# A change to a kernel

A Trainium2 kernel in raw Bass. Each change is traced through the code before it is run; then its result is given, and at the end why.

## The inputs

From the reference program:

~~~python
D_MODEL = 1024
BATCH = 1
SEQ = 512
DEPTH = 1
N_Q_HEADS = 8
N_KV_HEADS = 2
GROUP = N_Q_HEADS // N_KV_HEADS
HEAD_DIM = 64
ROT_DIM = HEAD_DIM // 4
ROPE_THETA = 500000.0
WINDOW = 128
ATTN_BLOCK = 128
ATTN_WIDTH = N_Q_HEADS * HEAD_DIM
KV_WIDTH = N_KV_HEADS * HEAD_DIM
HGRN_HEADS = 4
HGRN_KEY_DIM = 128
HGRN_VAL_DIM = 128
HGRN_KEY_WIDTH = HGRN_HEADS * HGRN_KEY_DIM
HGRN_WIDTH = HGRN_HEADS * HGRN_VAL_DIM
HGRN_CHUNK = 64
IN_SIZES = (ATTN_WIDTH, KV_WIDTH, KV_WIDTH,
            HGRN_KEY_WIDTH, HGRN_KEY_WIDTH, HGRN_WIDTH, HGRN_WIDTH,
            D_MODEL, D_MODEL)
IN_WIDTH = sum(IN_SIZES)
N_GROUPS = 4
EXPERTS_PER_GROUP = 8
N_EXPERTS = N_GROUPS * EXPERTS_PER_GROUP
TOP_K = 2
EXPERT_FF = 512
MOE_BLOCK = 128
NORM_EPS = 1e-6
CHUNK = 64
N_LEFT_CHUNKS = 8
BAND = (N_LEFT_CHUNKS + 1) * CHUNK
D_MIX = D_MODEL
D_ATTN = D_MIX // 2
N_HEADS = D_ATTN // HEAD_DIM
D_POOL = D_MIX - D_ATTN
POOL_WINDOWS = (2, 4, 8, 16)
N_POOL_GROUPS = len(POOL_WINDOWS)
def setup_inputs(seed=0):
    out = dict(first_inputs(seed))
    for name, value in second_inputs(seed + 1).items():
        if name != "x":
            out[name + "_2"] = value
    return out
def setup_inputs(seed=0):
    import zlib
    import numpy as np
    out = dict(_drawn_inputs(seed))
    spreads = {}
    factors = {'q_norm_w': 4.597,
     'k_norm_w': 7.335,
     'attn_sinks': 63.709,
     'hgrn_norm_w': 2.784,
     'b_router_group': 3.224,
     'q_norm_2': 7.971,
     'k_norm_2': 7.968}
    for name, (base, spread) in spreads.items():
        noise = np.random.default_rng([zlib.crc32(name.encode()), seed]).standard_normal(out[name].shape)
        drawn = base * np.exp(spread * noise) if base else spread * noise
        out[name] = __import__('jax').numpy.asarray(drawn.astype(out[name].dtype))
    for name, factor in factors.items():
        out[name] = (out[name] * factor).astype(out[name].dtype)
    return out
~~~

## The kernel

This version passes the check below. Parts that the changes do not touch are left out, as marked.

~~~python
from contextlib import ExitStack
import concourse.bass as bass
from concourse import mybir
ALU = mybir.AluOpType
ACT = mybir.ActivationFunctionType
AX = mybir.AxisListType
F32 = mybir.dt.float32
F32R = mybir.dt.float32r
I32 = mybir.dt.int32
U32 = mybir.dt.uint32
T, D, NB = 512, 1024, 4
EPS = 1e-6
WIN = 64
NE = 32
NP = NE // 2
GP = 2
# ... lines 17 to 30 left out
    def __init__(self, sem, by=1):
        self.sem, self.by, self.n, self.at, self.known = sem, by, 0, {}, False
# ... lines 33 to 35 left out
        assert self.known or key not in self.at, key
        self.at[key] = self.n
# ... lines 38 to 41 left out
    def __init__(self, e):
        self.e, self.past = e, {}
    def wait_ge(self, sig, key):
        v = sig.value(key)
        if self.past.get(id(sig), 0) < v:
            self.past[id(sig)] = v
            self.e.wait_ge(sig.sem, v)
# ... lines 49 to 55 left out
    def __init__(self):
        self.held = [False] * 8
        self.at = 0
        self.lo, self.hi = 0, 8
    def span(self, lo, hi):
        self.lo, self.hi, self.at = lo, hi, lo
    def take(self, n=1):
        for _ in range(16):
            b = self.at
            if b % n == 0 and b + n <= self.hi and not any(self.held[b:b + n]):
                break
            self.at = self.at + 1 if self.at + 1 < self.hi else self.lo
        else:
            raise ValueError("no bank is free")
        self.at = b + n if b + n < self.hi else self.lo
        return self.hold(b, n)
# ... lines 72 to 79 left out
class Unit:
    def __init__(self, key, src, kc, n):
        self.key, self.src, self.kc, self.n = key, src, kc, n
        self.raw = self.hi = self.lo = self.slot = self.done = self.half = self.made = self.four = None
        self.last = False
        self.raw_free, self.hl_free, self.lo_free = [], [], []
        self.hl_first = None
        self.by_halves = False
class Feed:
    def __init__(self, steps, units, first, ahead):
        self.steps, self.units, self.first, self.nh = steps, units, first, ahead
        self.split = self.taken = 0
        self.spread, self.rounded = False, False
# ... lines 93 to 99 left out
    def split_to(self, j):
        while self.split < min(j, len(self.units)):
            if self.units[self.split].four:
                u = self.first + self.split
                if self.rounded:
                    self.steps.extend([("hi", u, 1), ("lo", u, 1)])
                else:
                    self.steps.extend([("hi", u, 0), ("hi", u, 1), ("lo", u, 0), ("lo", u, 1)])
                self.split += 1
                self.rounded = False
                continue
            self.split_hi()
            self.split_lo()
# ... lines 113 to 128 left out
    def take(self, key):
        u = self.taken
        assert self.units[u].key == key, (self.units[u].key, key)
        self.split_to(u + (1 if self.spread else self.nh))
        self.taken += 1
        return self.first + u
# ... lines 135 to 140 left out
def make_plan_moe(I):
    plan = []
    for i in range(NP):
# ... lines 144 to 148 left out
        for h in range(2):
            for q in range(2):
                w = I["w_down_experts"][0, 2 * i + q].rearrange("(p k) n -> p k n", k=4)
# ... lines 152 to 162 stand in the diff
        self.key = key
        self.t3, self.b11, self.b21, self.b22 = unit(w12, "T3"), unit(w11), unit(w21), unit(w22)
        self.t2, self.t1, self.t4 = (unit(None, t) for t in ("T2", "T1", "T4"))
        self.loads = [self.t3, self.b11, self.b21, self.b22]
        self.plan = [self.t3, self.b11, self.b21, self.t2, self.t1, self.t4, self.b22]
SEVEN = ("S3", "A11", "A12", "S2", "S1", "A22", "S4")
# ... lines 169 to 180 stand in the diff
        loads.extend(q)
    for w, m in (("g", wg), ("u", wu)):
        both((pre, w, 0, 0), m, 0, 8, *FPARTS[0][0])
    for what in SETS:
        key = (pre, *what)
        if what[0] == "gu":
# ... lines 187 to 200 stand in the diff
ZS = ("za0", "za1", "zb0", "zb1")
# ... lines 202 to 216 left out
    p4 = []
    for c in range(2):
        p4.extend(units(("wo2",), I["w_out_2"][0], 0, 8, c * 512, c * 512 + 512))
    p5, l5, f5 = make_plan_ffn(I, "ffn2")
# ... lines 221 to 233 left out
def dense_steps(S, feed, key, nu, nbk, order=None):
    for ui in range(nu):
# ... lines 236 to 246 left out
def staged(S, feed, key, order, ahead):
    for ui, i in order:
        for step in ahead.get((ui, i), ()):
            S.append(step)
            if step[0] == "split":
                S.pop()
                feed.split_to(feed.taken + step[1])
        assert feed.units[feed.taken + ui].key == key and feed.split > feed.taken + ui
        S.append(("mm", key, ui, i, feed.first + feed.taken + ui))
        if ui == max(q for q, _ in order):
            S.append(("ev", key, i))
    feed.taken += 1 + max(q for q, _ in order)
def norm_steps(name, tb):
    return [("half", name, tb), ("normed", name, tb)]
def turn_steps(name, tb, b):
    return [("turn_rows", name, tb, b), ("turned", name, tb, b)]
# ... lines 263 to 271 left out
    feed.split = 1
    S.append(("norm", "n1", 1))
    split(1)
    n2, n3 = ("norm", "n1", 2), ("norm", "n1", 3)
# ... lines 276 to 279 left out
    feed = Feed(S, p1, 0, 2)
# ... lines 281 to 390 left out
        todo = [(h, lv) for h in range(4) for lv in range(8)]
# ... lines 392 to 423 left out
    feed.spread = True
    interleave(main, chain(attention(), hgrn()))
    feed.spread = False
# ... lines 427 to 441 left out
        at = S.index(("ev", ("wo", 0), i)) + 1
# ... lines 443 to 452 left out
        at = S.index(("ev", ("wo", 1), i)) + 1
# ... lines 454 to 479 left out
        for tb in blocks:
# ... lines 481 to 487 left out
        g, more = i // GP, i // GP + 1 < NP // GP
# ... lines 489 to 507 left out
    at = tail.index(next(q for q in tail if q[:2] == ("down", NP - 1)))
    home = {(0, 0): 4, (0, 1): 5, (1, 0): 0, (1, 1): 1, (2, 0): 6, (2, 1): 7, (3, 0): 2, (3, 1): 3}
    u, key = feed.first, ("ffn1", "g", 0, 0)
# ... lines 511 to 514 left out
    own = len(S)
# ... lines 516 to 525 left out
    S.extend(turn_steps("ffn1", 0, 4))
# ... lines 527 to 534 left out
    feed.split = 2
    done = tail[at:n] + [q for q in S[own:] if q[0] in ("down_part", "back", "added")]
# ... lines 537 to 539 left out
    key = (pre, "g", 0, 0)
# ... lines 541 to 543 left out
        for ui, i in [(1, b)] + rest:
# ... lines 545 to 547 left out
                S.extend([("ev", key, a), ("ev", key, b)] + turn_steps(pre, d, 4))
# ... lines 549 to 553 left out
        feed.taken = 2
    else:
        staged(S, feed, key, [(0, a), (0, b), (1, a), (1, b)] + rest,
               {(0, b): turn_steps(pre, c, 4), (1, a): turn_steps(pre, d, 6), (1, c): [("split", 3)]})
def schedule_ffn(S, feed, pre, order, name):
    first_gate_ffn(S, feed, pre, order)
    key = (pre, "u", 0, 0)
    for ui in range(2):
# ... lines 562 to 570 left out
    def turns(p, cut, blocks):
        return [("turn_hidden", pre, p, cut, tb, 6 + tb % 2) for tb in blocks]
    def gates(w, at):
        return [(w, pre, *at, t) for t in range(2)]
    past = None
    for what in SETS:
        behind = {j: [] for j in range(7)}
# ... lines 578 to 581 left out
        if what[0] == "gu":
            p, cut = what[1:]
            own = {1: ("R1",), 2: ("sg",), 3: ("R2", "R0"), 4: ("C22",), 5: ("C21", "sgb", "hb")}
# ... lines 585 to 587 left out
            if (p, cut) == (0, 1):
                behind[0].extend([("sum", pre, "x", "S1"), ("sum", pre, "x", "S2")])
# ... lines 590 to 596 stand in the diff
        else:
            p = what[1]
            behind[0].extend([("sum", pre, p, "S1"), ("sum", pre, p, "S2")])
# ... lines 600 to 656 stand in the diff
    def wo_steps(tb):
# ... lines 658 to 661 left out
                    S.extend({(0, 0): [("turn_rows", "ffn2", 3, 4)], (0, 1): norm_steps("ffn2", 1) + [("turned", "ffn2", 3, 4)],
                              (1, 0): [("turn_rows", "ffn2", 2, 6), ("hi", u, 0), ("hi", u, 1)],
                              (1, 1): [("lo", u, 0), ("lo", u, 1), ("turned", "ffn2", 2, 6), ("half", "ffn2", 0)]}[c, half])
# ... lines 665 to 754 left out
        S.extend(norm_steps("ffn2", 3))
# ... lines 756 to 758 left out
        S.extend(norm_steps("ffn2", 2))
# ... lines 760 to 764 left out
    next_feed.split = 2
def program(nc, I, out):
# ... lines 767 to 769 left out
    KB = 1024
    ring = base
    arena = base + 64 * KB
    def at(name, off, shape, dt=F32):
        n = 4
        for s in shape[1:]:
            n *= s
        o = arena + int(off * KB)
        assert o % 32 == 0 and o + n <= end, (name, off, n, end - arena)
        return nc.alloc_sbuf_tensor_at(name, shape, dt, offset=o)
    with ctx:
# ... lines 781 to 785 left out
        PS = ctx.enter_context(nc.psum_tensor("PS", [128, 8, 512], F32))
        raw = [nc.alloc_sbuf_tensor_at(f"raw{i}", [128, 2048], F32, offset=ring + i * 8 * KB) for i in range(4)]
        hi = [nc.alloc_sbuf_tensor_at(f"hi{i}", [128, 2048], F32R, offset=ring + (4 + i) * 8 * KB) for i in range(2)]
        lo = [nc.alloc_sbuf_tensor_at(f"lo{i}", [128, 2048], F32R, offset=ring + (6 + i) * 8 * KB) for i in range(2)]
        rawr = [nc.alloc_sbuf_tensor_at(f"rawr{i}", [128, 2048], F32R, offset=ring + i * 8 * KB) for i in range(4)]
# ... lines 791 to 799 left out
        x_sb = at("x_sb", 0, [128, NB, D])
# ... lines 801 to 900 left out
        rows = {n: at(f"row_{n}", o, [128, D]) for n, o in (("n1", 88), ("ffn1", 92), ("n2", 104), ("ffn2", 108))}
# ... lines 902 to 908 stand in the diff
        X11, X12, X21, X22 = ([x[:, 4 * k:4 * k + 4, 256 * r:256 * r + 256] for x in (fxh, fxl)] for r, k in ((0, 0), (0, 1), (1, 0), (1, 1)))
        LB = [[at(f"LB{i}{w}", 108 + 8 * i + 4 * q, [128, 4, 256], F32R)[:, :, :] for q, w in enumerate("hl")] for i in range(3)]
        HF8 = at("HF8", 88, [128, 8, T])
        S3f = at("S3f", 104, [128, 4, 256])
        FROM = {"S3": S3f[:, :, :], "S2": HF8[:, 0:4, 0:256], "S1": HF8[:, 0:4, 256:512], "S4": HF8[:, 4:8, 0:256], "A11": HF8[:, 0:4, 0:256],
# ... lines 914 to 916 left out
        SGT = [at(f"SGT{t}", 132 + 2 * t, [128, 512]) for t in range(2)]
        RA = [at(f"RA{t}", 136 + 2 * t, [128, 512]) for t in range(2)]
        RB = [at(f"RB{t}", (140, 20)[t], [128, 512]) for t in range(2)]
        xs2 = at("xs2", 32, [128, NB, D])
        xh2, xl2 = at("xh2", 48, [128, 8, T], F32R), at("xl2", 64, [128, 8, T], F32R)
# ... lines 922 to 936 left out
        ot = at("ot", 32, [128, NB, D])
        d_ident, d_first, d_const, d_late, d_out = (sig("d_" + n, 16) for n in ("ident", "first", "const", "late", "out"))
# ... lines 939 to 944 left out
        p_norm, a_norm, v_norm = sig("p_turned"), sig("a_norm"), sig("v_norm")
        a_hi, v_lo = sig("a_rounded"), sig("v_rest")
        p_mm, a_ev, v_ev = sig("p_product"), sig("a_evicted"), sig("v_evicted")
# ... lines 948 to 950 left out
        a_sum, v_sum = sig("a_sum"), sig("v_sum")
        d_T = {w: sig("d_" + w, 16) for w in ("T1", "T2", "T3", "T4")}
        p_m2, a_m2, v_m2, g_m2 = sig("p_mix2"), sig("a_mix2"), sig("v_mix2"), sig("g_mix2")
        class Moe:
            def __init__(self, n, loop):
                self.loop = loop
                self.w = [sig(f"{n}d_w{i}", 16) for i in range(NU)] if loop else d_w
                self.p, self.a, self.v = sig(n + "p_moe"), sig(n + "a_moe"), sig(n + "v_moe")
        p1, p2, p3, p4, p5, l3, l5, fours = make_plan(I)
        U = p1 + p2 + p3 + p4 + p5
        first_moe, first3 = len(p1), len(p1) + len(p2)
        first4 = first3 + len(p3)
        first5 = first4 + len(p4)
        def split_events(u):
            return [(a_hi, u), (v_lo, u)]
        def raw_done(q):
# ... lines 967 to 969 left out
            if q is f.t3:
                return split_events(U.index(f.t2)) + [(d_T["T4"], f.key)]
            return split_events(U.index({f.b11: f.t1, f.b21: f.t4, f.b22: f.b22}[q]))
# ... lines 973 to 979 stand in the diff
                k = next(j for j, x in enumerate(free) if x[1] is not raw5 or q.four)
                _, q.raw, q.raw_free = free.pop(k)
# ... lines 982 to 988 stand in the diff
                if u.src is None:
                    u.raw = {"T2": u.four.t3, "T1": u.four.b11, "T4": u.four.b21}[u.made].raw
        def raw_ends(loads):
            return [raw_done([q for q in loads if q.raw is raw[r]][-1]) for r in range(4)]
        def place(first, n, raws, his, los, at_raw, at_hl):
            for j in range(n):
                u = U[first + j]
                r, h = j % len(raws), j % len(his)
                u.raw, u.hi, u.lo = raws[r], his[h], los[h]
                u.raw_free = at_raw[r] if j < len(raws) else split_events(first + j - len(raws))
                u.hl_free = at_hl[h] if j < len(his) else [U[first + j - len(his)].done]
# ... lines 1000 to 1003 left out
        for group, first, n in ((p1, 0, len(p1)), (p2, first_moe, len(p2)), (p3, first3, len(p3)), (p5, first5, len(p5))):
            for j in range(n):
# ... lines 1006 to 1017 stand in the diff
        for j, u in enumerate(p4):
# ... lines 1019 to 1033 left out
        r2 = [[[u.done for u in p2 if u.slot == i][-1]] for i in range(NU)]
# ... lines 1035 to 1044 stand in the diff
            u.slot = (moe_raw + [raw5]).index(u.raw)
        before, experts, experts_again, after = [], [], [], []
# ... lines 1047 to 1054 left out
        n, done = schedule_opening(joint, feed3, experts_tail)
# ... lines 1056 to 1064 left out
        halved = {q[1] for steps in (before, joint, after) for q in steps if q[0] == "lo" and q[2:] == (0,) and not U[q[1]].made}
# ... lines 1066 to 1074 stand in the diff
                port.wait_ge(d_x[tb], 0)
            elif name == "ffn1":
                port.wait_ge(main.v, ("x", NP - 1, tb, c))
# ... lines 1078 to 1084 stand in the diff
            port.wait_ge(a_norm, (name, "h", tb, k // 4))
            port.wait_ge(v_norm, (name, "l", tb, k // 4))
        def operand(key):
            n = key[0]
            if n in ("ba", "bh"):
                xh, xl = (aTh, aTl) if n == "ba" else (hTh, hTl)
                def ready(port, k, i):
                    port.wait_ge(a_hg, ("aT" if n == "ba" else "hTh", k))
                    port.wait_ge(v_hg, ("aTl" if n == "ba" else "hTl", k))
                return xh, xl, False, ready
            if n == "wo":
                def ready(port, k, i):
                    port.wait_ge(v_ev, ("mT", k))
                return mTh, mTl, True, ready
# ... lines 1099 to 1108 stand in the diff
        def left_ready(port, key, j):
            if key[1] == "s":
                port.wait_ge(v_sum, (SEVEN[j] + "l", key[0], key[2]))
# ... lines 1112 to 1125 left out
        def sp_program(sp):
# ... lines 1127 to 1155 left out
            for q in l3 + p4 + l5:
                for s, k in q.raw_free:
                    sp.wait_ge(s, k)
# ... lines 1159 to 1170 stand in the diff
            e = sp.e
            for j, q in enumerate(p2):
# ... lines 1173 to 1175 left out
                dst = q.raw[:, 0:q.kc * q.n].rearrange("p (k n) -> p k n", k=q.kc)
                e.dma_start(dst, q.src).then_inc(*again.w[q.slot](u))
        def pool_program(pool):
# ... lines 1179 to 1203 left out
            pool.wait_ge(p_mm, (("ffn1", "g", 0, 0), 1, 3))
            for w, name in enumerate(("q_norm_2", "k_norm_2")):
                for h in range(2):
# ... lines 1207 to 1229 stand in the diff
                    if nxt == 1:
                        first_sum(f)
                    pool.wait_ge(v_lo, U.index(f.t3))
                    onto(f.t3, f.b11.src, "T2", f)
                elif j == 1:
                    pool.wait_ge(v_lo, U.index(f.b11))
                    onto(f.b11, f.t3.src, "T1", f)
# ... lines 1237 to 1247 stand in the diff
                if name in todo:
# ... lines 1249 to 1334 left out
        def pe_program(pe):
# ... lines 1336 to 1356 left out
            def turn_hidden(n, p, cut, tb, b):
                if (p, cut) == (0, 0):
                    src = sg4[tb]
                    pe.wait_ge(v_ev, ((n, "u", 0, 0), tb))
                else:
                    src = (SGT + RB)[tb]
                    pe.wait_ge(v_ev, (("ht", "hb")[tb // 2], n, p, cut, tb % 2))
                taken(b)
# ... lines 1365 to 1374 stand in the diff
                def bank_ready(t):
# ... lines 1376 to 1379 left out
                    elif key[1] == "s":
                        pe.wait_ge(v_sum, ("x", key[0], key[2], PAST[j], t))
                    elif j == 6:
                        pe.wait_ge(v_ev, ("C22", *at_set(key), t))
# ... lines 1384 to 1392 stand in the diff
                    pe.wait_ge(a_hi, (u, 0))
# ... lines 1394 to 1401 left out
                    for t in range(2):
                        part(t, 1, xh, h)
                        part(t, 1, xl, h)
                        pe.wait_ge(v_lo, u)
# ... lines 1406 to 1412 stand in the diff
                        pe.wait_ge(a_hi, u)
# ... lines 1414 to 1417 left out
                        part(t, 1, xh, l)
# ... lines 1419 to 1425 stand in the diff
                    elif j == 2:
# ... lines 1427 to 1429 left out
            def mm(key, ui, i, u, a=0, b=None):
# ... lines 1431 to 1712 left out
        def act_program(act):
            e = act.e
            def rounded(u, part=None):
# ... lines 1716 to 1722 left out
                for s, k in q.hl_first if part == 0 and q.hl_first else q.hl_free:
# ... lines 1724 to 1736 stand in the diff
            rooted = normed
            def turned(name, tb, b):
# ... lines 1739 to 1745 left out
            def turn_hidden(n, p, cut, tb, b):
                w = FPARTS[p][cut][1] - FPARTS[p][cut][0]
# ... lines 1748 to 1757 stand in the diff
                else:
# ... lines 1759 to 1765 stand in the diff
                else:
                    for tb in ((2, 3) if w == "A22" else (0, 1)):
                        act.wait_ge(a_ev, ("hT", n, p, 0 if w == "A11" else 1, tb))
# ... lines 1769 to 1775 left out
                else:
                    h = LEFT_H[j][0]
                    if j in (2, 4, 5, 6):
# ... lines 1779 to 1785 stand in the diff
            def R1(n, p, cut, t):
# ... lines 1787 to 2000 left out
# ... lines 2001 to 2007 stand in the diff
                    e.activation(s2[0][:, i, :], src[:, i, :], ACT.Square).then_inc(*a_m2(("sq", w, i)))
# ... lines 2009 to 2106 left out
        def dve_program(dve):
# ... lines 2108 to 2144 left out
            def turned(name, tb, b):
                _, th, tl, _ = NORMS[name]
                k, t = (slice(0, 4), slice(4, 8)), slice(tb * 128, tb * 128 + 128)
                for h in range(2):
# ... lines 2149 to 2167 stand in the diff
                else:
# ... lines 2169 to 2175 stand in the diff
                    dve.wait_ge(v_sum, ("S1", n, p))
                    e.scalar_tensor_tensor(out=a11, in0=a21, scalar=-1.0, in1=a11, op0=ALU.mult, op1=ALU.subtract).then_inc(*done)
                else:
                    dve.wait_ge(v_sum, ("S2", n, p))
                    e.scalar_tensor_tensor(out=a12, in0=a12, scalar=-1.0, in1=a11, op0=ALU.mult, op1=ALU.subtract).then_inc(*done)
# ... lines 2181 to 2187 stand in the diff
                dve.wait_ge(p_mm, ((n, "gu", p, cut), j, t))
                dve.wait_ge(a_ev, ({"C22": "R0", "C21": "R2"}[w], n, p, cut, t))
                e.tensor_tensor(r[t][:, f], r[t][:, f], PS[:, b + t, f], ALU.add).then_inc(*v_ev((w, n, p, cut, t)))
            def C22(*a):
                summed("C22", 4, *a)
            def C21(*a):
# ... lines 2194 to 2233 left out
                e.tensor_scalar(KF[:, :, :], ANG[:, :, :], 0.15915494309189535, None, ALU.mult).then_inc(*v_at("turns"))
                dve.wait_ge(v_at, "turns")
                e.tensor_copy(KI[:, :, :], KF[:, :, :]).then_inc(*v_at("whole"))
# ... lines 2237 to 2271 left out
            def ev(key, i):
# ... lines 2273 to 2300 left out
                elif n == "wo":
                    v = x_sb[:, i, key[1] * 512:key[1] * 512 + 512]
                    dve.wait_ge(p_mm, (key, 1, i))
                    e.tensor_tensor(v, v, o, ALU.add).then_inc(*v_ev(done))
                elif n in ("ffn1", "ffn2") and key[1] == "u":
                    _, _, p, cut = key
# ... lines 2307 to 2317 stand in the diff
            def at_square():
# ... lines 2319 to 2331 left out
                e.tensor_tensor(qkn[:, i, :, :], qkn[:, i, :, :], WQK[:, :, :], ALU.mult).then_inc(*v_at(("n2", i)))
# ... lines 2333 to 2520 left out
                e.tensor_tensor(eq, eq, bc(dec, 1, full), ALU.mult).then_inc(*v_rt((n, "order")))
# ... lines 2522 to 2592 left out
            dve_steps(before + experts)
# ... lines 2594 to 2604 stand in the diff
                dve.wait_ge(v_m2, ("rq", w))
# ... lines 2606 to 2608 left out
            def m2_pool(gi):
# ... lines 2610 to 2674 left out
            def m2_pooled(gi, b):
                dve.wait_ge(a_m2, ("pTh", gi))
                e.scalar_tensor_tensor(out=pTl[:, gi, :], in0=PS[:, b, :], scalar=psc[:, gi:gi + 1], in1=pTh[:, gi, :].bitcast(F32),
                                       op0=ALU.mult, op1=ALU.subtract).then_inc(*v_m2(("pTl", gi)))
            def wo2(tb, c, half):
                if half:
# ... lines 2681 to 2687 stand in the diff
# ... lines 2688 to 2697 left out
        for _, whole, over in engines:
# ... lines 2699 to 2798 left out
def kernel(**inputs):
# ... lines 2800 to 2809 left out
    def rows(a):
        return np.broadcast_to(a.reshape(1, -1), (128, a.size))
# ... lines 2812 to 2825 left out
    I = {n: nc.dram_tensor("in_" + n, a.shape, mybir.dt.from_np(a.dtype), kind="ExternalInput").ap()
# ... lines 2827 to 2831 left out
~~~

## The check

Each version is built for the chip and then run in the instruction-level simulator with its race detector on. The run must end, and the outputs must be finite and agree with the reference within bounds. A version can fail by a data race, a semaphore race, a deadlock, NaN or inf, wrong values, a read of memory that it has not written, or a refusal by the build. The simulator fills memory that was never written with NaN and refuses most reads of bytes that still belong to an earlier tile.

## Change 1, to the kernel above

~~~diff
--- before.py
+++ after.py
@@ -152,11 +152,11 @@
                 plan.append(Unit(("d", i, h), w[:, 2 * h:2 * h + 2, :], 2, D))
     return plan
 FPARTS = [[(0, 512), (512, 1024)], [(1024, 1536), (1536, 2048)], [(2048, 2432), (2432, 2816)]]
-NS = 2
+NS = 3
 class Four:
-    def __init__(self, key, w11, w12, w21, w22, n):
+    def __init__(self, key, w11, w12, w21, w22, n, kc=4):
         def unit(src, made=None):
-            q = Unit(key, src, 4, n)
+            q = Unit(key, src, kc, n)
             q.four, q.made = self, made
             q.by_halves = key[1] == "gu"
             return q
@@ -169,12 +169,16 @@
 BANK = (4, 0, 2, 0, 0, 4, 0)
 PAST = {2: 1, 3: 1, 4: 3, 5: 0, 6: 4}
 QUARTER = [(1, 1), (0, 0), (0, 0), (1, 0), (1, 1), (1, 0), (0, 1)]
-SETS = [("gu", 0, 1), ("s", 0), ("gu", 1, 0), ("gu", 1, 1), ("s", 1), ("gu", 2, 0), ("gu", 2, 1)]
+SETS = [("gu", 0, 1), ("s", 0), ("gu", 1, 0), ("gu", 1, 1), ("s", 1), ("gu", 2, 0), ("gu", 2, 1), ("s", 2)]
+ROWS = (2, 3, 0, 1)
+LAST = [(2, 6), (5, 4)]
+def chunks(p):
+    return 4 if p == "x" else (FPARTS[p][0][1] - FPARTS[p][0][0]) // 128
 def make_plan_ffn(I, pre):
     plan, loads, fours = [], [], {}
     wg, wu, wd = (I[f"{pre}_w_{n}_2"][0] for n in ("gate", "up", "down"))
-    def rows(w, k, a, b):
-        return w[k * 128:k * 128 + 512, a:b].rearrange("(k p) n -> p k n", p=128)
+    def rows(w, k, a, b, kc=4):
+        return w[k * 128:(k + kc) * 128, a:b].rearrange("(k p) n -> p k n", p=128)
     def both(*a):
         q = units(*a)
         plan.extend(q)
@@ -187,14 +191,11 @@
             a, b = FPARTS[what[1]][what[2]]
             q = Four(key, rows(wg, 0, a, b), rows(wu, 0, a, b), rows(wg, 4, a, b), rows(wu, 4, a, b), b - a)
         else:
-            k = FPARTS[what[1]][0][0] // 128
-            q = Four(key, rows(wd, k, 0, 512), rows(wd, k, 512, 1024), rows(wd, k + 4, 0, 512), rows(wd, k + 4, 512, 1024), 512)
+            k, kc = FPARTS[what[1]][0][0] // 128, chunks(what[1])
+            q = Four(key, *(rows(wd, r, c, c + 512, kc) for r in (k, k + kc) for c in (0, 512)), 512, kc)
         fours[key] = q
         plan.extend(q.plan)
         loads.extend(q.loads)
-    p = len(FPARTS) - 1
-    for c in range(2):
-        both((pre, "d", p, c), wd, FPARTS[p][0][0] // 128, FPARTS[p][1][1] // 128, c * 512, c * 512 + 512)
     return plan, loads, fours
 INP = [("qa", 0, 512), ("kv", 512, 768), ("qh", 768, 1280), ("fh", 1280, 1792), ("gh", 2304, 2816), ("ih", 1792, 2304),
        ("za0", 2816, 3328), ("za1", 3328, 3840), ("zb0", 3840, 4352), ("zb1", 4352, 4864)]
@@ -590,7 +591,7 @@
                 behind[1].extend(split_left(pre, "x", "S2") + split_left(pre, "x", "S1") + [("sum", pre, "x", "S4")])
                 behind[2].extend(split_left(pre, "x", "S4") + turns(0, 0, (0, 1)))
                 behind[3].extend(turns(0, 0, (2, 3)))
-            if p < NS and cut:
+            if cut:
                 behind[4].extend([("sum", pre, p, "S3")] + split_left(pre, p, "S3"))
                 behind[5].extend(split_left(pre, p, "A11"))
             past = (p, cut)
@@ -600,57 +601,57 @@
             for j, w in ((0, "S2"), (1, "A12"), (2, "S1"), (3, "A22"), (4, "S4")):
                 behind[j].extend(split_left(pre, p, w))
             behind[1].extend(("seed", pre, p, t) for t in range(2))
-            for j, js in ((0, (0,)), (3, (3,)), (4, (4,)), (5, (5,)), (6, (2, 6))):
+            for j, js in ((0, (0,)), (3, (3,)), (4, (4,)), (5, (5,)), (6, (2, 6))) if p < NS - 1 else ((0, (0,)), (3, (3, 2)), (4, (4,))):
                 behind[j].extend(("seven_x", pre, p, q, t) for q in js for t in range(2))
             behind[2].append(("sum", pre, p, "S4"))
+            if p == NS - 1:
+                behind[4].extend(("half", name, tb) for tb in ROWS)
+                behind[5].extend([("seven_x", pre, p, 5, 0), ("normed", name, 2), ("seven_x", pre, p, 5, 1)])
+                if name == "final":
+                    behind[5].append(("normed", name, 3))
             past = None
         for j in range(7):
             u = feed.take((pre, *what))
             S.extend(ahead if j == 0 else ())
+            if (j, *what) == (6, "s", NS - 1):
+                end_ffn(S, feed, pre, name, u)
+                break
             S.append(("seven", (pre, *what), j, u))
             feed.split_first()
             if j == 0 and what[1:] == (0, 1):
                 feed.split_to(feed.taken + 2)
             S.extend(behind[j])
+            if (j, *what) == (5, "s", NS - 1) and name != "final":
+                v = feed.first + feed.split
+                S.extend([("hi", v, 0), ("hi", v, 1), ("lo", v, 0), ("lo", v, 1), ("normed", name, 3)])
+                feed.split += 1
             if j == 0:
                 if what[0] == "s":
                     feed.split_to(feed.taken + 2)
                 S.extend(upper)
-    p = len(FPARTS) - 1
-    key = (pre, "d", p, 0)
-    for ui in range(2):
-        u = feed.take(key)
-        if ui == 0:
-            S.extend(gates("ht", past) + turns(*past, (2, 3)))
-        for i in range(4) if ui else (2, 3, 0, 1):
-            S.append(("mm", key, ui, i, u))
-            if ui:
-                S.append(("ev", key, i))
-            elif i == 3:
-                S.extend(turns(*past, (0, 1)))
-    feed.split_to(feed.taken + 2)
-    last = {(0, 1): [("half", name, tb) for tb in range(NB)], (1, 1): [("normed", name, 0)], (0, 2): [("normed", name, 1)],
-            (1, 3): [("normed", name, 2)]}
-    if name != "final":
-        last[(0, 3)] = turn_steps(name, 0, 4)
-        u = feed.first + feed.split
-        last[(1, 2)] = [("turn_rows", name, 1, 6), ("hi", u, 0), ("hi", u, 1), ("lo", u, 0), ("lo", u, 1), ("turned", name, 1, 6)]
-        del last[(1, 3)]
-        feed.split += 2
-    staged(S, feed, (pre, "d", p, 1), [(0, 0), (0, 1), (1, 0), (1, 1), (0, 2), (0, 3), (1, 2), (1, 3)], last)
+def end_ffn(S, feed, pre, name, u):
+    p = NS - 1
+    key = (pre, "s", p)
     if name == "final":
-        S.append(("normed", name, 3))
-    else:
-        S.extend([("hi", u + 1, 0), ("normed", name, 2), ("hi", u + 1, 1), ("lo", u + 1, 0), ("lo", u + 1, 1), ("normed", name, 3)])
+        S.append(("seven", key, 6, u))
+        for t in range(2):
+            S.extend([("seven_x", pre, p, 6, t), ("normed", name, t)])
+        return
+    v = feed.first + feed.split
+    S.append(("seven", key, 6, u, (0,)))
+    S.extend(turn_steps(name, 2, 6))
+    S.append(("seven", key, 6, u, (1,)))
+    S.extend(turn_steps(name, 3, 4))
+    S.extend([("hi", v, 0), ("seven_x", pre, p, 6, 0), ("hi", v, 1), ("seven_x", pre, p, 6, 1), ("lo", v, 0), ("normed", name, 0),
+              ("lo", v, 1), ("normed", name, 1)])
+    feed.split += 1
 def split_left(pre, p, w):
     return [("sum_hi", pre, p, w), ("sum_lo", pre, p, w)]
 def schedule_mixer2(S, feed, p4, first4, next_feed):
     banks = Banks()
     out_feed = Feed(S, p4, first4, 4)
-    staged(S, feed, ("in2", 0), [(0, 0), (0, 1), (1, 0), (1, 1), (0, 2), (0, 3), (1, 2), (1, 3)],
-           {(1, 0): turn_steps("n2", 2, 4), (1, 1): turn_steps("n2", 3, 6),
-            (0, 2): [("m2_bias",)],
-            (1, 2): [("split", 3)]})
+    staged(S, feed, ("in2", 0), [(0, 2), (0, 3), (1, 2), (1, 3), (0, 0), (0, 1), (1, 0), (1, 1)],
+           {(1, 2): turn_steps("n2", 0, 4), (1, 3): turn_steps("n2", 1, 6), (0, 0): [("m2_bias",)], (1, 0): [("split", 3)]})
     banks.span(4, 8)
     main = [dense_steps(S, feed, ("in2", c), 2, 4) for c in (1, 3, 2)]
     feed.spread = True
@@ -902,7 +903,6 @@
         fxh, fxl = at("xh_ffn", 48, [128, 8, T], F32R), at("xl_ffn", 64, [128, 8, T], F32R)
         SG4 = at("SG4", 124, [128, 4, T])
         sg4 = [SG4[:, i, :] for i in range(4)]
-        fth, ftl = at("th_ffn", 108, [128, 6, T], F32R), at("tl_ffn", 120, [128, 6, T], F32R)
         raw5 = at("raw5", 24, [128, 2048])
         XS3, XS2, XS4 = ([at(f"{n}{w}", o + 4 * i, [128, 4, 256], F32R)[:, :, :] for i, w in enumerate("hl")]
                          for n, o in (("XS3", 40), ("XS2", 32), ("XS4", 80)))
@@ -973,7 +973,7 @@
         def raw_place(q):
             f = q.four
             return U.index(q) if not f else U.index({f.t3: f.t2, f.b11: f.t1, f.b21: f.t4, f.b22: f.b22}[q]) + (0.5 if q is f.t3 else 0)
-        def place_ffn(first, n, loads, at_raw, at_hl, at_fifth, own=(), odd=0):
+        def place_ffn(first, n, loads, at_raw, at_hl, at_fifth, own=()):
             free = [(j - 4, raw[j], at_raw[j]) for j in range(4)] + [(first + 1.5, raw5, at_fifth)]
             for q in loads:
                 free.sort(key=lambda x: x[0])
@@ -982,7 +982,7 @@
                 free.append((raw_place(q), q.raw, raw_done(q)))
             for j in range(n):
                 u = U[first + j]
-                u.hi, u.lo = own[j] if j < len(own) else (hi[(j + odd) % 2], lo[(j + odd) % 2])
+                u.hi, u.lo = own[j] if j < len(own) else (hi[j % 2], lo[j % 2])
                 u.hl_free = at_hl[j] if j < len(at_hl) else [U[first + j - 2].done]
                 if j >= len(at_hl) and U[first + j - 2].half and u.n <= U[first + j - 2].n:
                     u.hl_first = [U[first + j - 2].half]
@@ -1006,12 +1006,12 @@
                 key = group[j].key
                 ui = sum(1 for q in group[:j] if q.key == key)
                 if group is not p2:
-                    nbk = 4 if key[0][:3] != "ffn" or key[1] == "d" else 2
+                    nbk = 4 if key[0][:3] != "ffn" else 2
                     if key[0][:3] == "ffn" and key[1] in ("g", "u"):
                         nbk = (FPARTS[key[2]][key[3]][1] - FPARTS[key[2]][key[3]][0]) // 128
                     group[j].last = key not in [q.key for q in group[j + 1:]]
                     group[j].done = (p_mm, (key, ui, 0 if key[0] == "ffn2" and key[1:] in (("g", 0, 0), ("u", 0, 0)) and not (key[1] == "u" and ui) else
-                                             1 if key[1:] == ("d", 2, 0) and ui == 0 else nbk - 1))
+                                             1 if key == ("in2", 0) else nbk - 1))
         main, again = Moe("", False), Moe("l_", True)
         for u in p2:
             u.done = (main.p, ("d", NP - 1, 1) if u.key[:2] == ("d", NP - 1) else u.key)
@@ -1035,10 +1035,9 @@
         place_ffn(first3, len(p3), l3, [r2[3], r2[4], r2[5], r2[0]],
                   [r2[12] + r2[2], [(main.p, ("cols", NP // GP - 1, 7))] + r2[1], r2[6] + r2[8], r2[7] + r2[9]], [p3[1].done], head)
         r3, h3 = raw_ends(l3), ends(first3, len(p3), 2, lambda u: [U[u].done])
-        whi = [hi[1], hi[0], lo[1], lo[0]]
-        place(first4, len(p4), raw, whi, rawr, r3, [h3[1], h3[0], h3[1], h3[0]])
+        place(first4, len(p4), raw, hi + lo, rawr, r3, [h3[0], h3[1], h3[0], h3[1]])
         h4 = [[(p_m2, ("wo2", 0, j // 2, j % 2))] for j in range(4)]
-        place_ffn(first5, len(p5), l5, h4, h4[0:2], [(p_m2, ("val", 6)), (p_m2, ("val", 7))], odd=1)
+        place_ffn(first5, len(p5), l5, h4, h4[0:2], [(p_m2, ("val", 6)), (p_m2, ("val", 7))])
         for j in range(2):
             p5[j].lo_free = h4[2 + j]
         for u in p1 + l3 + p4 + l5:
@@ -1066,9 +1065,9 @@
         NORMS = {
             "n1": ([xs1[:, tb, :] for tb in range(NB)], xTh, xTl, (0, 1, 2, 3)),
             "ffn1": ([xs_f1[:, tb, :] for tb in range(NB)], fxh, fxl, (0, 1, 2, 3)),
-            "n2": ([xs2[:, tb, :] for tb in range(NB)], xh2, xl2, (0, 1, 2, 3)),
+            "n2": ([xs2[:, tb, :] for tb in range(NB)], xh2, xl2, ROWS),
             "ffn2": ([xs_f2[tb][:, :] for tb in range(NB)], fxh, fxl, (3, 2, 1, 0)),
-            "final": ([ot[:, tb, :] for tb in range(NB)], None, None, (0, 1, 2, 3)),
+            "final": ([ot[:, tb, :] for tb in range(NB)], None, None, ROWS),
         }
         def x_ready(port, name, tb, c):
             if name == "n1":
@@ -1078,7 +1077,9 @@
             elif name == "ffn2":
                 port.wait_ge(v_m2, ("x", tb, c))
             else:
-                port.wait_ge(v_ev, (("ffn1" if name == "n2" else "ffn2", "d", 2, c), tb))
+                port.wait_ge(v_sum, ("x", "ffn1" if name == "n2" else "ffn2", NS - 1, LAST[tb // 2][c], tb % 2))
+        def columns(name, tb):
+            return (1, 0) if name in ("n2", "final") and tb >= 2 else (0, 1)
         def normed_rows(port, name, tb, k):
             if tb is None:
                 tb = NORMS[name][3][3]
@@ -1099,10 +1100,6 @@
             if n == "in2":
                 return xh2, xl2, key[1] != 3, lambda port, k, i: normed_rows(port, "n2", i if key[1] == 0 else None, k)
             if n in ("ffn1", "ffn2"):
-                if key[1] == "d":
-                    def ready(port, k, i):
-                        port.wait_ge(v_ev, ("h", n, key[2], k // 3, i))
-                    return fth, ftl, True, ready
                 by_rows = key[2:] == (0, 0)
                 return fxh, fxl, by_rows, lambda port, k, i: normed_rows(port, n, i if by_rows else None, k)
             return xTh, xTl, n in ("qa", "kv", "ih", "gh"), lambda port, k, i: normed_rows(port, "n1", i if n == "qa" else None, k)
@@ -1159,12 +1156,12 @@
                 load(U.index(q), d_w)
             sp.wait_ge(p_mm, (("ffn2", "gu", 2, 1), 6, 1))
             e.dma_start(FNB[:, :], I["final_norm_2"].partition_broadcast(128)[:, 0, :]).then_inc(*d_late(0))
-            for tb in range(NB):
+            for tb in ROWS:
                 for c in range(2):
                     sp.wait_ge(v_norm, ("final", "x", tb, c))
                     e.dma_start(out[0, tb * 128:tb * 128 + 128, c * 512:c * 512 + 512],
                                 ot[:, tb, c * 512:c * 512 + 512]).then_inc(*d_out((tb, c)))
-            sp.wait_ge(d_out, (NB - 1, 1))
+            sp.wait_ge(d_out, (ROWS[-1], 1))
             sp.wait_ge(d_z[0], 14)
             sp.wait_ge(d_z[1], 15)
         def sp_again(sp):
@@ -1207,23 +1204,23 @@
                     e.dma_start(qkw[64 * h:64 * h + 64, w:w + 1], I[name].rearrange("o d -> d o")).then_inc(*d_b((w, h)))
             e.dma_start(PW[:, :, :], I["pool_w_2"][0].rearrange("g c d -> c g d")).then_inc(*d_b("pool"))
             def m2_bias():
-                pool.wait_ge(v_norm, ("n2", "l", 3, 1))
+                pool.wait_ge(v_norm, ("n2", "l", ROWS[-1], 1))
                 e.dma_start(Bt[:, :, :], I["rel_tile"]).then_inc(*d_bt(0))
                 pool.wait_ge(d_bt, 0)
                 e.tensor_tensor(Bt[:, :, 128:256], Bt[:, :, 128:256], bc(cst("cmask"), 1, [128, 8, 128]),
                                 ALU.add).then_inc(*g_m2("bias"))
-                pool.wait_ge(v_ev, (("ffn1", "d", 2, 1), 3))
+                pool.wait_ge(p_mm, (("ffn1", "s", NS - 1), 6, 1))
                 e.memset(up[:, :, 0:16], 0.0).then_inc(*g_m2("up0"))
             def m2_row():
                 pool.wait_ge(v_m2, ("dd", 3))
                 row("ffn2")
             def onto(t, src, key, f):
-                dst = t.raw[:, 0:4 * t.n]
-                e.dma_start(dst.rearrange("p (k n) -> p k n", k=4) if t is not f.b21 else dst, src, accum_op=ALU.add).then_inc(*d_T[key](f.key))
+                dst = t.raw[:, 0:t.kc * t.n]
+                e.dma_start(dst.rearrange("p (k n) -> p k n", k=t.kc) if t is not f.b21 else dst, src, accum_op=ALU.add).then_inc(*d_T[key](f.key))
             def first_sum(f):
                 pool.wait_ge(d_w[f.t3.slot], U.index(f.t3))
                 onto(f.t3, f.b22.src, "T3", f)
-            def seven(key, j, u):
+            def seven(key, j, u, ts=None):
                 f = fours[key]
                 nxt = SETS.index(key[1:]) + 1
                 if j == 0:
@@ -1237,11 +1234,11 @@
                 elif j == 2:
                     pool.wait_ge(v_lo, U.index(f.b21))
                     pool.wait_ge(d_T["T2"], key)
-                    onto(f.b21, f.t3.raw[:, 0:4 * f.t3.n], "T4", f)
+                    onto(f.b21, f.t3.raw[:, 0:f.t3.kc * f.t3.n], "T4", f)
                     if nxt < len(SETS):
                         first_sum(fours[(key[0], *SETS[nxt])])
-                elif j == 6 and key == ("ffn1", "s", 1):
-                    pool.wait_ge(v_sum, ("S3l", "ffn1", 1))
+                elif j == 3 and key == ("ffn1", "s", NS - 1):
+                    pool.wait_ge(v_sum, ("S3l", "ffn1", NS - 1))
                     row("n2")
             todo = {"m2_bias": m2_bias, "m2_row": m2_row, "seven": seven}
             for name, *a in after:
@@ -1365,10 +1362,11 @@
                 for j in range((FPARTS[p][cut][1] - FPARTS[p][cut][0]) // 128):
                     x = e.transpose(PS[:, b, j * 128:j * 128 + 128], src[:, j * 128:j * 128 + 128], ident)
                 x.then_inc(*p_norm(("hT", n, p, cut, tb)))
-                freed[b] = [(v_ev, ("h", n, p, cut, tb))] if p == NS else [(a_ev, ("hT", n, p, cut, tb))]
-            def seven(key, j, u):
+                freed[b] = [(a_ev, ("hT", n, p, cut, tb))]
+            def seven(key, j, u, ts=(0, 1)):
                 q = U[u]
-                h, l = (x[:, 0:4 * q.n].rearrange("p (k n) -> p k n", k=4) for x in (q.hi, q.lo))
+                h, l = (x[:, 0:q.kc * q.n].rearrange("p (k n) -> p k n", k=q.kc) for x in (q.hi, q.lo))
+                parts = (range(q.kc // 2), range(q.kc // 2, q.kc))
                 xh, xl = (LEFT_H if key[1] == "s" else LEFT_X)[j]
                 more = j in PAST
                 by_halves = key[1] == "gu"
@@ -1384,9 +1382,9 @@
                     else:
                         pe.wait_ge(a_ev, ({4: "R2", 5: "R0"}[j], *at_set(key), t))
                 def part(t, half, x, w, last=False):
-                    for k in (2 * half, 2 * half + 1):
+                    for k in parts[half]:
                         m = e.matmul(PS[:, BANK[j] + t, 0:q.n], x[:, k, t * 128:t * 128 + 128], w[:, k, :],
-                                     start=k == 0 and x is xh and w is h and not more, stop=last and k == 3, skip_group_check=more)
+                                     start=k == 0 and x is xh and w is h and not more, stop=last and k == q.kc - 1, skip_group_check=more)
                     return m
                 if by_halves:
                     left_ready(pe, key, j)
@@ -1406,7 +1404,7 @@
                         part(t, 1, xh, l, True).then_inc(*p_mm((key, j, t)))
                 else:
                     pe.wait_ge(a_sum, (SEVEN[j], key[0], key[2]))
-                    for t in range(2):
+                    for t in ts:
                         bank_ready(t)
                         pe.wait_ge(a_hi, (u, 0))
                         part(t, 0, xh, h)
@@ -1419,7 +1417,7 @@
                         left_ready(pe, key, j)
                         part(t, 0, xl, h)
                         part(t, 1, xl, h, True).then_inc(*p_mm((key, j, t)))
-                for t in range(2):
+                for t in ts:
                     b = BANK[j] + t
                     if key[1] == "s":
                         freed[b] = [(v_sum, ("x", key[0], key[2], j, t))]
@@ -1724,13 +1722,14 @@
                     act.wait_ge(s, k)
                 e.copy(q.hi[:, a:b], q.raw[:, a:b]).then_inc(*a_hi((u, 0) if part == 0 else u))
             def half(name, tb):
-                x_ready(act, name, tb, 0)
-                e.activation(NORMS[name][0][tb][:, 0:512], x_sb[:, tb, 0:512], ACT.Square,
+                q = columns(name, tb)[0]
+                x_ready(act, name, tb, q)
+                e.activation(NORMS[name][0][tb][:, q * 512:q * 512 + 512], x_sb[:, tb, q * 512:q * 512 + 512], ACT.Square,
                              accum_out=ssa[:, tb:tb + 1]).then_inc(*a_norm((name, "sqa", tb)))
             def normed(name, tb):
-                c = slice(tb, tb + 1)
-                x_ready(act, name, tb, 1)
-                e.activation(NORMS[name][0][tb][:, 512:1024], x_sb[:, tb, 512:1024], ACT.Square,
+                c, q = slice(tb, tb + 1), columns(name, tb)[1]
+                x_ready(act, name, tb, q)
+                e.activation(NORMS[name][0][tb][:, q * 512:q * 512 + 512], x_sb[:, tb, q * 512:q * 512 + 512], ACT.Square,
                              accum_out=ss4[:, c]).then_inc(*a_norm((name, "sq", tb)))
                 act.wait_ge(v_norm, (name, "ms", tb))
                 e.activation(sd4[:, c], ms4[:, c], ACT.Sqrt).then_inc(*a_norm((name, "sd", tb)))
@@ -1748,10 +1747,6 @@
                 t = slice(tb * 128, tb * 128 + 128)
                 v = PS[:, b, 0:w].rearrange("p (k t) -> p k t", t=128)
                 act.wait_ge(p_norm, ("hT", n, p, cut, tb))
-                if p == NS:
-                    act.wait_ge(p_mm, ((n, "s", NS - 1), 6, 1))
-                    e.copy(fth[:, 3 * cut:3 * cut + 3, t], v).then_inc(*a_ev(("hT", n, p, cut, tb)))
-                    return
                 old = p - 1 if p else "x"
                 if cut and tb >= 2:
                     act.wait_ge(v_sum, ("A22l", n, old) if p else ("S1", n, old))
@@ -1759,7 +1754,7 @@
                     act.wait_ge(v_sum, ("S4l" if cut else ("S2l", "S1l")[tb // 2], n, old))
                     if not cut and not p:
                         act.wait_ge(v_sum, ("S2", n, old))
-                e.copy(HF8[:, 4 * cut:4 * cut + 4, t], v).then_inc(*a_ev(("hT", n, p, cut, tb)))
+                e.copy(HF8[:, 4 * cut:4 * cut + w // 128, t], v).then_inc(*a_ev(("hT", n, p, cut, tb)))
             def sum_hi(n, p, w):
                 if w[0] == "S":
                     act.wait_ge(v_sum, (w, n, p))
@@ -1779,7 +1774,8 @@
                         act.wait_ge(p_mm, ((n, "s", p), {2: 0, 4: 1, 5: 2, 6: 3}[j], 1))
                     elif p:
                         act.wait_ge(p_mm, ((n, "s", p - 1), {0: 5, 1: 4, 3: 6}[j], 1))
-                e.copy(h, FROM[w]).then_inc(*a_sum((w, n, p)))
+                c = chunks(p)
+                e.copy(h[:, 0:c, :], FROM[w][:, 0:c, :]).then_inc(*a_sum((w, n, p)))
             def first_onto_second(key, t, w):
                 act.wait_ge(p_mm, (key, 1, t))
                 e.copy(PS[:, 2 + t, 0:w], PS[:, t, 0:w]).then_inc(*a_ev(("R1", *key, t)))
@@ -2001,7 +1997,7 @@
             yield act_steps, {}
             def m2_norm(w):
                 src, qs = (qn, kn)[w], QS2[:, 32 * w:32 * w + 32]
-                for i in range(NB):
+                for i in range(NB) if w else ROWS:
                     act.wait_ge(a_ev if w else v_ev, (("in2", w), i))
                     if w:
                         act.wait_ge(v_m2, ("ss", 0, i))
@@ -2149,19 +2145,14 @@
                     dve.wait_ge(a_norm, (name, "h", tb, h))
                     e.tensor_tensor(tl[:, k[h], t], PS[:, b + h, :].rearrange("p (k t) -> p k t", k=4), th[:, k[h], t].bitcast(F32),
                                     ALU.subtract).then_inc(*v_norm((name, "l", tb, h)))
-            def turn_hidden(n, p, cut, tb, b):
-                if p == NS:
-                    t = slice(tb * 128, tb * 128 + 128)
-                    dve.wait_ge(a_ev, ("hT", n, p, cut, tb))
-                    e.tensor_tensor(ftl[:, 3 * cut:3 * cut + 3, t], PS[:, b, 0:384].rearrange("p (k t) -> p k t", t=128),
-                                    fth[:, 3 * cut:3 * cut + 3, t].bitcast(F32), ALU.subtract).then_inc(*v_ev(("h", n, p, cut, tb)))
             def whole(n, q):
                 k = slice(4 * q, 4 * q + 4)
                 for tb in range(NB):
                     normed_rows(dve, n, tb, 4 * q)
                 e.tensor_tensor(HF8[:, k, :], fxh[:, k, :].bitcast(F32), fxl[:, k, :].bitcast(F32), ALU.add).then_inc(*v_sum(("whole", n, q)))
             def sum_(n, p, w):
-                a11, a12, a21, a22 = (HF8[:, 4 * k:4 * k + 4, 256 * r:256 * r + 256] for r, k in ((0, 0), (0, 1), (1, 0), (1, 1)))
+                kc = chunks(p)
+                a11, a12, a21, a22 = (HF8[:, 4 * k:4 * k + kc, 256 * r:256 * r + 256] for r, k in ((0, 0), (0, 1), (1, 0), (1, 1)))
                 done = v_sum((w, n, p))
                 if p == "x":
                     dve.wait_ge(v_sum, ("whole", n, 1))
@@ -2169,7 +2160,7 @@
                     for tb in range(NB) if w == "S3" else (2, 3):
                         dve.wait_ge(a_ev, ("hT", n, p, 0 if w == "S3" else 1, tb))
                 if w == "S3":
-                    e.tensor_tensor(S3f[:, :, :], a11, a21, ALU.subtract).then_inc(*done)
+                    e.tensor_tensor(S3f[:, 0:kc, :], a11, a21, ALU.subtract).then_inc(*done)
                 elif w == "S1":
                     e.tensor_tensor(a21, a22, a21, ALU.subtract).then_inc(*done)
                 elif w == "S2":
@@ -2181,7 +2172,8 @@
             def sum_lo(n, p, w):
                 h, l = (LEFT_X if p == "x" else LEFT_H)[SEVEN.index(w)]
                 dve.wait_ge(a_sum, (w, n, p))
-                e.tensor_tensor(l, FROM[w], h.bitcast(F32), ALU.subtract).then_inc(*v_sum((w + "l", n, p)))
+                c = slice(0, chunks(p))
+                e.tensor_tensor(l[:, c, :], FROM[w][:, c, :], h[:, c, :].bitcast(F32), ALU.subtract).then_inc(*v_sum((w + "l", n, p)))
             def summed(w, j, n, p, cut, t):
                 f = slice(0, FPARTS[p][cut][1] - FPARTS[p][cut][0])
                 r, b = {"C22": (RA, 0), "C21": (RB, 4)}[w]
@@ -2307,11 +2299,6 @@
                     dve.wait_ge(p_mm, (key, 1, i))
                     dve.wait_ge(a_ev, ((n, "g", p, cut), i))
                     e.tensor_tensor(sg4[i][:, :], sg4[i][:, :], o, ALU.mult).then_inc(*v_ev(done))
-                elif n in ("ffn1", "ffn2") and key[1] == "d":
-                    v = x_sb[:, i, key[3] * 512:key[3] * 512 + 512]
-                    dve.wait_ge(p_mm, (key, 1, i))
-                    dve.wait_ge(v_sum, ("x", n, NS - 1, {(0, 0): 2, (0, 1): 5, (1, 0): 6, (1, 1): 4}[i // 2, key[3]], i % 2))
-                    e.scalar_tensor_tensor(out=v, in0=o, scalar=0.5, in1=v, op0=ALU.mult, op1=ALU.add).then_inc(*v_ev(done))
                 elif n == "in2" and key[1] == 0:
                     dve.wait_ge(p_mm, (key, 1, i))
                     e.tensor_copy(qn[:, i, :], o).then_inc(*v_ev(done))
@@ -2594,11 +2581,12 @@
             yield dve_steps, {}
             def m2_norm(w):
                 src, qs = (qn, kn)[w], QS2[:, 32 * w:32 * w + 32]
-                for i in range(NB):
+                order = range(NB) if w else ROWS
+                for i in order:
                     dve.wait_ge(a_m2, ("sq", w, i))
                     e.tensor_reduce(qs[:, 8 * i:8 * i + 8], s2[0][:, i, :].rearrange("p (h d) -> p h d", h=8), AX.X,
                                     ALU.add).then_inc(*v_m2(("ss", w, i)))
-                dve.wait_ge(v_m2, ("ss", w, 3))
+                dve.wait_ge(v_m2, ("ss", w, order[-1]))
                 e.tensor_scalar(qs, qs, 1.0 / 64, EPS, ALU.mult, ALU.add).then_inc(*v_m2(("ms", w)))
                 dve.wait_ge(a_m2, ("sd", w))
                 e.reciprocal(qs, qs).then_inc(*v_m2(("rq", w)))
@@ -2681,7 +2669,7 @@
                     v = x_sb[:, tb, c * 512:c * 512 + 512]
                     dve.wait_ge(p_m2, ("wo2", tb, c, 1))
                     e.tensor_tensor(v, v, PS[:, c, :], ALU.add).then_inc(*v_m2(("x", tb, c)))
-            todo = {"sum": sum_, "sum_lo": sum_lo, "whole": whole, "C22": C22, "C21": C21, "ht": hidden_top, "hb": hidden_end, "seven_x": seven_x, "half": half, "normed": normed, "turned": turned, "turn_hidden": turn_hidden, "ev": ev, "m2_norm": m2_norm, "m2_pool": m2_pool, "m2_scores": m2_scores, "m2_weights": m2_weights,
+            todo = {"sum": sum_, "sum_lo": sum_lo, "whole": whole, "C22": C22, "C21": C21, "ht": hidden_top, "hb": hidden_end, "seven_x": seven_x, "half": half, "normed": normed, "turned": turned, "ev": ev, "m2_norm": m2_norm, "m2_pool": m2_pool, "m2_scores": m2_scores, "m2_weights": m2_weights,
                     "m2_values": m2_values, "m2_pooled": m2_pooled, "wo2": wo2, "lo": todo["lo"]}
             for name, *a in after:
                 if name in todo:
~~~

### Trace

1. The hunks, in order.
- `NS` 2→3. `Four` and `unit` take `kc`. `SETS` gains `("s", 2)`. `ROWS`, `LAST` and `chunks` are new.
- `make_plan_ffn` builds set `s,2` as a `Four` with kc=3 and drops four "d" units.
- `schedule_ffn`: S3/A11 sums for p=2, new `seven_x` placement, norm steps inside `s,2`, new `end_ffn`.
- `schedule_mixer2`: in2 block order 2,3,0,1.
- `fth/ftl` (108 to 132 KB) removed. `odd` and `whi` removed, so the hi/lo slots of p4 and p5 change parity. `done` keys change.
- `NORMS`, `x_ready`, `columns`: row order and column order. SP output order follows `ROWS`.
- Pool: `m2_bias` waits, `row("n2")` at j=3 of `s,2`, kc in `onto`.
- PE: `parts`, `ts`. ACT/DVE: partial-width copies into HF8, S3f and LB, and the removed branches for p==NS. `m2_norm(0)` uses `ROWS`.

2. Weights of `s,2`. `FPARTS[2][0]` is (2048, 2432), so k=16 and kc=3. The blocks are rows 16..18 and 19..21, ending at 22·128=2816. The tuple order (k,0), (k,512), (k+3,0), (k+3,512) is w11, w12, w21, w22. Each raw uses 3·512=1536 of 2048 columns. `onto` slices `t.kc * t.n`=1536 on both sides. The shapes close.

3. Hidden turn for p=2. w=384 gives v three chunks, and the target is `HF8[:, 4 * cut:4 * cut + w // 128, t]`, chunks 0..2 or 4..6. `sum_` takes `4 * k:4 * k + kc`, the same chunks. `sum_hi` and `sum_lo` cut `FROM[w][:, 0:c, :]` with c=3, so chunks 3 and 7, stale from p=1, are never read. With old=1 the overwrite waits on `S2l`, `S1l`, `S4l`, `A22l` of set 1. HF8 is ordered.

4. PE with kc=3: parts are range(0,1) and range(1,3). `start` falls at k=0, `stop` at k=2. Does part 0 stay inside the first rounded half? Half of 1536 is 768 columns and k=0 needs 512; a cut at (kc//2)·n=512 also covers it. The cut itself (lines 1716 to 1722) is left out.

5. PSUM bits in bank 2 for `s,2`. gu,2,x has n=384, and j=2 accumulates onto a 512-column seed copied by ACT. The Trainium skill's PSUM page states that ACT writes change no written bits, so columns 384..511 need bits set earlier. BANK gives bank 2 only to j=2, and `not more` makes start False there, so nothing in the 384-wide sets clears it. Bits set by 512-wide products survive. Bank 0 (j=1) and bank 4 (j=0) start afresh 512 wide. No fault.

6. `LAST = [(2, 6), (5, 4)]` against the removed dict, which had 5 for (0,1) and 6 for (1,0). Which is right? j=6 is S4·B22: S4 carries a12 (tokens 0..255), B22 gives columns 512.., so the quarter is row 0, column 1. j=5 is A22·T4, with B21 in T4: row 1, column 0. `QUARTER[6]`=(0,1) and `QUARTER[5]`=(1,0) agree as (row, column). The old code did its column-0 pass first and thus waited on j=6 before any column-1 block, so its swap was harmless. The new table is the exact one. j=0 on (1,1) and j=3 on (1,0) come before 4 and 5.

7. Norm waits in `s,2`. behind[4] is S4 split, `seven_x` 4, then `half` 2,3,0,1. tb 2,3 use `columns`=(1,0), first q=1 → j=4, already queued; tb 0,1 use q=0 → j=2, queued in behind[3]. behind[5] is `seven_x` 5,0; normed 2 (q=0 → j=5, t=0); `seven_x` 5,1; then normed 3. The end has `seven_x` 6,t before normed t. Every ACT wait meets an earlier DVE step. DVE `half` and `normed` bodies are left out.

8. `end_ffn` for n2. PE runs j=6 t=0, turn 2 in banks 6,7, j=6 t=1, turn 3 in banks 4,5. Banks 6,7 are freed by `a_ev hT`, banks 4,5 by `seven_x` 5. j=6 waits on `seven_x` 4,t and S4l, both earlier. ACT: turned 2, turned 3, hi v 0, hi v 1, normed 0, normed 1. DVE: turned 2,3, `seven_x` 6,0 and 6,1, lo, normed. `freed` is set only for `ts`, and keys (key,6,0) and (key,6,1) are incremented once each. No cycle.

9. Feed count. At j=5 `take` splits to u+2, past j=6, so v is the first in2 unit and split grows by 1; `end_ffn` takes the second. in2,0 then has both units split, which satisfies `feed.split > feed.taken + ui`. For ffn2, `split_first` after j=5 runs with split equal to the list length; its body is left out, so a bounds guard there is unproven.

10. Slot parity. The old ffn plan has 4+49+4=57 units, the new 4+56=60; with 8 in2 units p3 goes from 65 to 68. Its last two units sit in hi[0], hi[1], so `hi + lo` with h3[0], h3[1], h3[0], h3[1] matches. p5[0] takes hi[0] (p4 unit 0, h4[0]) and lo[0] (p4 unit 2, h4[2] = `lo_free`). Consistent.

11. `done` for in2,0: the order ends (0,0),(0,1) and (1,0),(1,1), so block 1 is last for each ui, as the new key says. `NORMS["n2"][3][3]` is 1, the last row block turned. Turns 0 and 1 come before (1,2) and (1,3), ahead of the products on blocks 0,1, and `m2_bias` follows them. `m2_norm(0)` reduces 2,3,0,1 and waits on `order[-1]`=1. Every last-of-group key moved with the order.

12. Overlaps. S3f and row n2 share 104..108; the pool waits on S3l of `s,2`, after both readers of S3f. xs2 and ot (32..48) lie over XS2/XS3, last read in gu,2,1; the first write waits on an `s,2` product, issued later on PE, whose matmuls the Trainium skill's TensorE page says complete in program order. LB (108..132) loses its neighbour `fth/ftl`. `up` waits on the last product of `s,2`. FNB is loaded after gu,2,1 j=6; its address is left out. If it lay over HF8 it would now race, but a wait on that very product fits buffers read by gu products (fx or XS4), which `s,2` does not touch.

13. Raw slots. in2 units may not use raw5 (`is not raw5 or q.four`), so they take raws freed by T3/T2, B11/T1 and later, at splits that come before v is rounded. `first_sum` for `s,2` comes from gu,2,1 at nxt=7, and `s,2` at nxt=8 starts none. No circular load is seen.

14. Weighing. No printed line gives a certain fault. The open places are the guard in `split_first`, FNB's address and the DVE `half` body. The riskiest new access is the norm of rows 2,3 while j=6 is pending; it is closed by `LAST` with `columns`, whose (5,4) entries name the last writers of those rows. The forecast is that the version passes.

Verdict before the run: it passes the check (chance of passing: 80 in 100).

### Result

The version passed the check.

## Why change 1 passed

A near version failed with a data race:

~~~text
RaceCondition: Single-core race (core 0)
WRITE(hi0_53) without proper synchronization with prior op READ(hi0_53) which is PE instruction #5156, but this WRITE is only synchronized with PE instructions through #5141.
Prior Instruction I-16469 :  PE Matmult out=[dt.float32@PS_set:[[4096, 128], [1, 512]]] in=[dt.float32r@hi0_53_set:[[2048, 128], [1, 512]], dt.float32r@xl2_201_set:[[4096, 128], [1, 128]]] start_tensor_calc=False stop_tensor_calc=False tile_size=(128, 128) tile_position=(0, 0) 
Current Instruction I-3002 : ACT TensorCopy wait:S[p_product]>=277 out=[dt.float32r@hi0_53_set:[[2048, 128], [1, 2048]]] in=[dt.float32@raw0_49_set:[[2048, 128], [1, 2048]]]  update:S[a_rounded]++1
~~~

From that version to this one:

~~~diff
--- before.py
+++ after.py
@@ -1012,5 +1012,5 @@
                     group[j].last = key not in [q.key for q in group[j + 1:]]
                     group[j].done = (p_mm, (key, ui, 0 if key[0] == "ffn2" and key[1:] in (("g", 0, 0), ("u", 0, 0)) and not (key[1] == "u" and ui) else
-                                             nbk - 1))
+                                             1 if key == ("in2", 0) else nbk - 1))
         main, again = Moe("", False), Moe("l_", True)
         for u in p2:
~~~

The place where the near version broke was the reuse of the rounded weight slot behind the first in2 products. `schedule_mixer2` now runs them as `[(0, 2), (0, 3), (1, 2), (1, 3), (0, 0), (0, 1), (1, 0), (1, 1)]`, so unit 0 is last read at block 1. `(1, 0): [("split", 3)]` then rounds a third unit. Two slots alternate (`hi[j % 2]`) and `u.hl_free` is `[U[first + j - 2].done]`, so ACT waits on unit 0's `done`. The line `1 if key == ("in2", 0) else nbk - 1` makes that the block 1 product.

The near version kept `nbk - 1`, block 3, which this order issues before blocks 0 and 1. Its message fits: an ACT TensorCopy into `hi0_53`, waiting `S[p_product]>=277`, is ordered only through PE #5141, while PE #5156 still reads `hi0_53` with `xl2_201`. The copy is likely the rounding of the first `("in2", 1)` unit and the read likely a block 0 or 1 product; the message names neither unit nor block.

The deciding rule comes from code and message: where a slot is released by a product's count alone, that product must be the one issued last on the bytes it frees, or one issued after that. The TensorE page says matmuls complete in program order, so that one count covers the earlier reads.

The trace in hindsight. The forecast was right. Step 11 decided it: block 1 is last for each unit and the new key says so. It did not follow that key to `hl_free` and the third split, and step 14 ranked the norm of rows 2 and 3 as riskier, though the near run broke at the slot release. One detail of step 12 is wrong: `fth` and `ftl` (108 to 132 KB) were not a neighbour of LB but lay over the same bytes, which is why the removed ACT branch waited on the last product of the last `s` set. Removing them takes that overlap away, so the step's conclusion stands. Step 13 (raw slots), step 12 (FNB's address), step 9 (`split_first`) and step 5 (which earlier products set the bits of bank 2) rested partly on left-out lines or inference. The pass settles in the simulator the doubts over FNB, `split_first` and the DVE `half` body; step 4's half cut was left out too and raised no error. On a chip these are not run.

To carry over. When a change reorders the blocks of a product group, find every release key built from "the last block" and check that it names the block now issued last for each unit, before the next write to that unit's slot.
